# A change to a kernel

A Trainium2 kernel in raw Bass. Each change is traced through the code before it is run; then its result is given, and at the end why.

## The inputs

From the reference program:

~~~python
D_MODEL = 1024
BATCH = 1
SEQ = 1024
DEPTH = 2
DEC_BATCH = 8
DEC_SEQ = 8
PAST_LEN = 1024
PAGE_SIZE = 128
N_A_LAYERS = DEPTH // 2
N_B_LAYERS = DEPTH - N_A_LAYERS
D_CONV = D_MODEL
CONV_W = 3
N_HEADS = 16
HEAD_DIM = 64
D_ATT = N_HEADS * HEAD_DIM
D_PLE = 256
Q_BLOCK = 128
EPS = 1e-6
NEG_INF = -1e30
kernel_name = "yoco_shortconv_forgetting_attention_step"
_drawn_inputs = setup_inputs
def setup_inputs(seed: int = 0) -> dict:
    key = jax.random.key(seed)
    ks = jax.random.split(key, 24)
    f32 = jnp.float32
    n_pages = PAST_LEN // PAGE_SIZE
    n_pool = (5 * DEC_BATCH * n_pages) // 4
    nrm = lambda k, shape, s: jax.random.normal(k, shape, f32) * s
    x_prompt = nrm(ks[0], (BATCH, SEQ, D_MODEL), 1.0)
    x_sample = nrm(ks[1], (DEC_BATCH, DEC_SEQ, D_MODEL), 1.0)
    p_prompt = nrm(ks[2], (DEPTH, BATCH, SEQ, D_PLE), 1.0)
    p_sample = nrm(ks[3], (DEPTH, DEC_BATCH, DEC_SEQ, D_PLE), 1.0)
    state_conv = nrm(ks[4], (N_A_LAYERS, DEC_BATCH, CONV_W - 1, D_CONV), 1.0)
    cache_k = nrm(ks[5], (n_pool, PAGE_SIZE, N_HEADS, HEAD_DIM), 1.0)
    cache_v = nrm(ks[6], (n_pool, PAGE_SIZE, N_HEADS, HEAD_DIM), 1.0)
    head_bias = 2.0 + 4.0 * jax.random.uniform(ks[7], (N_HEADS,), f32)
    cache_logf = jax.nn.log_sigmoid(head_bias + nrm(ks[8], (n_pool, PAGE_SIZE, N_HEADS), 1.0))
    page_table = jax.random.permutation(ks[9], n_pool)[:DEC_BATCH * n_pages].reshape(
        DEC_BATCH, n_pages).astype(jnp.int32)
    norm_a = 1.0 + nrm(ks[10], (N_A_LAYERS, D_MODEL), 0.02)
    w_in_a = nrm(ks[11], (N_A_LAYERS, D_MODEL, 4 * D_CONV), D_MODEL ** -0.5)
    conv_w_a = nrm(ks[12], (N_A_LAYERS, CONV_W, D_CONV), CONV_W ** -0.5)
    w_out_a = nrm(ks[13], (N_A_LAYERS, D_CONV, D_MODEL), 0.5 * D_CONV ** -0.5)
    norm_kv = 1.0 + nrm(ks[14], (D_MODEL,), 0.02)
    w_kv = nrm(ks[15], (D_MODEL, 2 * D_ATT + N_HEADS), D_MODEL ** -0.5)
    b_f = 2.0 + 4.0 * jax.random.uniform(ks[16], (N_HEADS,), f32)
    norm_b = 1.0 + nrm(ks[17], (N_B_LAYERS, D_MODEL), 0.02)
    w_in_b = nrm(ks[18], (N_B_LAYERS, D_MODEL, 2 * D_ATT), D_MODEL ** -0.5)
    w_out_b = nrm(ks[19], (N_B_LAYERS, D_ATT, D_MODEL), 0.5 * D_ATT ** -0.5)
    w_ple_proj = nrm(ks[20], (DEPTH, D_PLE, D_MODEL), 0.5 * D_PLE ** -0.5)
    w_ple_gate = nrm(ks[21], (DEPTH, D_MODEL, D_MODEL), D_MODEL ** -0.5)
    norm_f = 1.0 + nrm(ks[22], (D_MODEL,), 0.02)
    return {
        "x_prompt": x_prompt, "x_sample": x_sample, "p_prompt": p_prompt, "p_sample": p_sample,
        "state_conv": state_conv, "cache_k": cache_k, "cache_v": cache_v, "cache_logf": cache_logf,
        "page_table": page_table,
        "norm_a": norm_a, "w_in_a": w_in_a, "conv_w_a": conv_w_a, "w_out_a": w_out_a,
        "norm_kv": norm_kv, "w_kv": w_kv, "b_f": b_f,
        "norm_b": norm_b, "w_in_b": w_in_b, "w_out_b": w_out_b,
        "w_ple_proj": w_ple_proj, "w_ple_gate": w_ple_gate, "norm_f": norm_f,
    }
def setup_inputs(seed=0):
    import zlib
    import numpy as np
    out = dict(_drawn_inputs(seed))
    spreads = {}
    factors = {'norm_kv': 2.871, 'norm_b': 8.0, 'norm_f': 2.824}
    for name, (base, spread) in spreads.items():
        noise = np.random.default_rng([zlib.crc32(name.encode()), seed]).standard_normal(out[name].shape)
        drawn = base * np.exp(spread * noise) if base else spread * noise
        out[name] = __import__('jax').numpy.asarray(drawn.astype(out[name].dtype))
    for name, factor in factors.items():
        out[name] = (out[name] * factor).astype(out[name].dtype)
    return out
~~~

## The kernel

This version passes the check below. Parts that the changes do not touch are left out, as marked.

~~~python
from contextlib import ExitStack
import numpy as np
import concourse.bass as bass
from concourse import mybir
F32 = mybir.dt.float32
F32R = mybir.dt.float32r
BF16 = mybir.dt.bfloat16
I32 = mybir.dt.int32
ALU = mybir.AluOpType
ACT = mybir.ActivationFunctionType
AXX = mybir.AxisListType.X
P = 128
D = 1024
KC = D // P
SEQ, DB, DS = 1024, 8, 8
NS = DB * DS
TT = SEQ + NS
PLE, PC = 256, 2
H, HD = 16, 64
NPAIR = H // 2
# ... lines 21 to 24 left out
SCALE = HD ** -0.5
# ... lines 26 to 30 left out
G_A, G_KV, G_B, G_F, G_CW, G_ST, G_N = 0, 1, 2, 3, 4, 7, 24
N_A1, N_A2, N_A3, N_F, N_B1, N_B2, N_B3, N_END = 0, 32, 40, 48, 49, 81, 89, 97
# ... lines 33 to 35 left out
B_B2 = B_B1 + 96
# ... lines 37 to 47 left out
PIECES = 48
assert sum(x[1] for x in STEPS if x[0] == "D") == PIECES
P_OFF = [sum((x + 1) * P for x in range(qb)) for qb in range(2 * QG + 1)]
# ... lines 51 to 57 stand in the diff
}
START = {name: n for per in LEAD.values() for name, n in per.items()}
def f(x):
    return x.bitcast(F32)
def program(nc, a, o, d):
    es = ExitStack()
    with es:
        def sb(ctx, name, shape, dt=F32):
            return ctx.enter_context(nc.sbuf_tensor(name, shape, dt))
        def sem(name):
            return es.enter_context(nc.semaphore(name))
        raw = sb(es, "w_raw", [P, 2, KC + PC, P])
        whi = sb(es, "w_hi", [P, 2, KC + PC, P], F32R)
        wlo = sb(es, "w_lo", [P, 2, KC + PC, P], F32R)
        ident = sb(es, "ident", [P, P])
        ones = sb(es, "ones", [P, P])
        tri = sb(es, "tri", [P, P])
        identb = sb(es, "identb", [P, P], BF16)
        maskb = sb(es, "maskb", [P, P], BF16)
        same = sb(es, "same", [NS, NS])
        maskQ = sb(es, "maskQ", [NS, NS], BF16)
# ... lines 79 to 84 stand in the diff
        sl.close()
        qd = sb(es, "qd", [P, NPAIR, DB, 2 * DS])
        knT = sb(es, "knT", [P, NPAIR, NS])
        zsS = sb(es, "zsS", [P, NPAIR, NS])
        vnew = sb(es, "vnew", [NS, D])
        lfn = sb(es, "lfn", [P, 9, H])
        cn = sb(es, "cn", [NS, H])
        sh = ExitStack()
# ... lines 93 to 119 stand in the diff
        QA = sb(s1, "QA", [P, 2, SEQ], F32R)
        QB = sb(s1, "QB", [HD + AUG, 2, SEQ], F32R)
# ... lines 122 to 127 left out
        zf = sb(s1, "zf", [P, TT])
        yT = sb(s1, "yT", [P, TT])
# ... lines 130 to 157 left out
        Osb = sb(s2, "Osb", [P, 2, P])
        s2.close()
# ... lines 160 to 176 stand in the diff
        sems = {k: sem(k) for k in names}
        def loaded(n0, per=2, i=0):
            return 32 * (n0 // 2 + 1) + 16 * per * i
# ... lines 180 to 183 left out
        w_kv, w_in_b, w_out_b = wv(a["w_kv"]), wv(a["w_in_b"][0]), wv(a["w_out_b"][0])
# ... lines 185 to 194 left out
        o_yp = o["y_prompt"][0].rearrange("(t p) c -> p t c", p=P)
        o_ys = o["y_sample"].rearrange("b t c -> (b t) c")
# ... lines 197 to 203 left out
        def at_pair(t, j):
            return t[:, bass.ds(j, 1)]
        @block.sync
        def _(sp):
# ... lines 208 to 210 left out
            for src, r, n in ((a["norm_a"][0:1, :], G_A, 1), (row(a["norm_kv"]), G_KV, 1),
# ... lines 212 to 214 left out
                sp.dma_start(sZ[r:r + n, 0:D], src).then_inc(sems["in_rows"], 16)
            sp.dma_start(Y[:, 4:8, 0:D], x_p[:, 4:8, :]).then_inc(sems["in_x1"], 16)
            sp.dma_start(sA[0:NS, 0:D], x_s).then_inc(sems["in_x2"], 16)
# ... lines 218 to 224 left out
            def load(n, par, src, proj=None, cols=P):
                sp.wait_ge(sems["w_split"], START["w_split"] + n - 1)
                sp.sem_inc(sems["sp_step"], 1)
                if proj is None:
                    for c in (0, 4):
                        sp.dma_start(raw[:, par, c:c + 4, 0:cols], src[:, c:c + 4, :]).then_inc(sems[f"w_in{par}"], 16)
# ... lines 231 to 238 stand in the diff
                for dst, src in ((sA[:, 0:D], p_p[r][:, 0:4, :]), (sZ[:, 0:D], p_p[r][:, 4:8, :])):
                    sp.dma_start(dst.rearrange("p (t c) -> p t c", c=PLE), src).then_inc(sems[f"ple{r}_in"], 16)
                sp.dma_start(sU[0:NS, 0:PLE], p_s[r]).then_inc(sems[f"ple{r}_in"], 16)
# ... lines 242 to 245 left out
            with sp.Fori(0, KC) as j:
                for t in range(4):
                    load(4 * j + t, t % 2, w_in_a[:, :, bass.ds(A1_COLS[t] + P * j, P)])
                    with nc.allow_non_contiguous_dma(reason="16 log forget values per row"):
                        for pg in (2 * t, 2 * t + 1):
                            sp.dma_start(at_pair(LFP[:, pg], j).rearrange("p b h -> p (b h)"), cl[page(j, pg), :]).then_inc(sems["s_logf"], 16)
            load_out(N_A2, w_out_a)
            sp.wait_ge(sems["dve_evac"], START["dve_evac"] + ED_A2)
            load_feed(N_A3, 0)
            sp.wait_ge(sems["uc_act"], 2)
            sp.dma_start(o["conv_prompt"][0, 0], sC[0:2, 0:D]).then_inc(sems["uc_out"], 16)
            sp.dma_start(o["conv_sample"][0].rearrange("b w c -> (b w) c"), sC[2:18, 0:D]).then_inc(sems["uc_out"], 16)
            with nc.allow_non_contiguous_dma(reason="the last 16 columns of w_kv"):
                load(N_F, N_F % 2, w_kv[:, :, 2 * D:2 * D + H], cols=H)
            sp.wait_ge(sems["x_sum"], START["x_sum"] + 8)
            for k in range(KC):
                sp.dma_start(d["x"][k], X[:, k, :]).then_inc(sems["x_parked"], 16)
            load(N_B1, N_B1 % 2, w_kv[:, :, 0:P])
# ... lines 264 to 279 left out
                sp.wait_ge(sems["kv_nat"], 6 * j + 3 * t + 3)
                sp.sem_inc(sems["sp_step"], 1)
                o_p, o_s = o_kv[t]
                sp.dma_start(o_p[:, :, bass.ds(P * j, P)], KN[:, 0:8, :]).then_inc(sems["kv_out"], 16)
                sp.dma_start(o_s[:, bass.ds(P * j, P)], KN[0:NS, 8, :]).then_inc(sems["kv_out"], 16)
# ... lines 285 to 301 left out
                sp.wait_ge(sems["o_done"], START["o_done"] + 4 * j + 4)
# ... lines 303 to 317 left out
            half1(NPAIR - 1, False)
            sp.wait_ge(sems["y_out"], START["y_out"] + 16 * NPAIR)
            sp.wait_ge(sems["kv_out"], START["kv_out"] + 64 * NPAIR)
# ... lines 321 to 326 stand in the diff
                    if pg == 0:
                        sp.wait_ge(sems["s_pv"], START["s_pv"] + b)
# ... lines 329 to 335 left out
                    sp.sem_inc(sems["sp_step"], 1)
                    sp.dma_start(Kr[:, pg, :], ck[rows, :]).then_inc(sems[f"k_in{pg}"], 16)
# ... lines 338 to 355 stand in the diff
        def _(g):
            g.memset(ones[:, :], 1.0)
            g.memset(ident[:, :], 0.0)
# ... lines 359 to 382 left out
            g.drain().then_inc(sems["const_ready"], 1)
            def gain(par, r, count, done=None):
# ... lines 385 to 412 left out
            for t in range(1, 4):
                gain_b1(0, t)
# ... lines 415 to 420 stand in the diff
                pe.sem_inc(sems[k], n)
            mm, tp = pe.matmul, pe.transpose
            def tile(n, par, bank, free, hr=None, k0=0, nk=KC, hi=Hhi, lo=Hlo):
                pe.wait_ge(sems["w_split"], START["w_split"] + n + 1)
# ... lines 425 to 435 left out
            pe.wait_ge(sems["const_ready"], 1)
# ... lines 437 to 440 left out
            for k in range(KC):
                for h_ in range(2):
                    if k == 0:
                        pe.wait_ge(sems[f"in_x{h_}"], 16)
                    else:
                        pe.wait_ge(sems[("x_act", "x_dve")[h_]], (k, 2 * k - 1)[h_])
                    for i in range(4):
                        last = tp(PS[:, h_, i * P:(i + 1) * P], Y[:, 4 * h_ + i, k * P:(k + 1) * P], ident[:, :])
                    last.then_inc(sems["x_turned"], 1)
# ... lines 450 to 456 stand in the diff
            with pe.Fori(0, KC) as j:
                for t in range(4):
                    free = [lambda b: pe.wait_ge(sems["dve_evac"], START["dve_evac"] + 6 * j - 3 + b + 1), lambda b: pe.wait_ge(sems["act_evac"], 6 * j + b + 1),
                            lambda b: pe.wait_ge(sems["dve_evac"], START["dve_evac"] + 6 * j + b + 1), lambda b: pe.wait_ge(sems["act_evac"], 6 * j + 3 + b + 1)][t]
                    tile(4 * j + t, t % 2, 0, free, hr=0)
            def out_tiles(n0, ed0, hr):
                with pe.Fori(0, KC // 2) as i:
                    for u in range(2):
                        tile(n0 + 2 * i + u, (n0 + u) % 2, 0,
                             lambda b: pe.wait_ge(sems["dve_evac"], START["dve_evac"] + ed0 + 6 * i + 3 * u - 3 + b + 1), hr=hr)
            def feed(r, n0, ea0, ed0, hr):
# ... lines 468 to 479 left out
                pe.wait_ge(sems["dve_evac"], START["dve_evac"] + ed0)
                with pe.Fori(0, KC // 2) as i:
                    for u in range(2):
                        n, par = n0 + 2 * i + u, (n0 + u) % 2
                        tile(n, par, 0, lambda b: pe.wait_ge(sems["act_evac"], ea0 + 6 * i + 3 * u - 3 + b + 1), hr=hr)
                        tile(n, par, 3, lambda b: pe.wait_ge(sems["dve_evac"], START["dve_evac"] + ed0 + 6 * i + 3 * u - 3 + b + 1),
                             k0=KC, nk=PC, hi=PTh, lo=PTl)
# ... lines 487 to 509 left out
            def dense_piece(j, half, p):
                i, b, k = 2 * half + p // 24, p % 24 // KC, p % KC
                g_ = 4 * j + 3 + i
                par = (N_B1 + 3 + i) % 2
                if p % 24 == 0:
                    pe.wait_ge(sems["w_split"], START["w_split"] + N_B1 + g_ + 1)
# ... lines 516 to 527 left out
                    pe.wait_ge(sems["staged"], 3 * j + (1, 3)[t])
                if i == 2:
                    pe.wait_ge(sems["kv_nat"], 6 * j + 3 * t + 1)
# ... lines 531 to 534 left out
                last.then_inc(sems["kv_turned"], 1)
# ... lines 536 to 540 left out
                    pe.wait_ge(sems["kq_lo"], 3 * j + 2 + hh)
# ... lines 542 to 555 left out
                    pe.wait_ge(sems["kv_nat"], 6 * j + 6 + 3 * hh)
                pe.wait_ge(sems["p_lo"], START["p_lo"] + 24 * j + u - 1)
# ... lines 558 to 566 left out
                    pe.wait_ge(sems["o_done"], START["o_done"] + 4 * j + 2 * hh + grp)
                    pe.wait_ge(sems["v_lo"], j + 1)
                pe.wait_ge(sems["p_lo"], START["p_lo"] + 24 * j + u + 1)
# ... lines 570 to 603 left out
            pe.wait_ge(sems["p_lo"], START["p_lo"] + 24 * NPAIR)
            pe.wait_ge(sems["o_done"], START["o_done"] + 4 * NPAIR)
# ... lines 606 to 630 left out
                pe.wait_ge(sems["s_osb"], START["s_osb"] + b)
# ... lines 632 to 654 left out
                    pe.wait_ge(sems["s_pt1"], START["s_pt1"] + 2 * b + 1 + s_)
# ... lines 656 to 665 left out
                pe.wait_ge(sems["s_osb"], START["s_osb"] + b + 1)
# ... lines 667 to 673 left out
                pe.wait_ge(sems["s_pt1"], START["s_pt1"] + 2 * b)
# ... lines 675 to 696 left out
            with pe.Fori(0, DB - 1) as b:
                sample_batch(b, True)
# ... lines 699 to 715 stand in the diff
            for k, n in LEAD["scalar"].items():
                act.sem_inc(sems[k], n)
            af = act.activation
            def w_hi(par, blocks, count=None, gained=None, nk=KC):
                if gained is None:
                    act.wait_ge(sems[f"w_in{par}"], count)
                else:
# ... lines 723 to 738 stand in the diff
                    af(rs[:, s:e], PS[:, 3 + b, 0:e - s], ACT.Sqrt, scale=1.0 / D, bias=small[:, 31:32]).then_inc(sems[f"n{r}_rt"], 1)
# ... lines 740 to 753 stand in the diff
                for t in range(4):
                    act.drain()
# ... lines 756 to 759 left out
                    if t in (0, 2):
                        act.wait_ge(sems["dve_evac"], START["dve_evac"] + 6 * j)
                        for b, (s, e) in enumerate(BLK):
                            act.wait_ge(sems["block_done"], START["block_done"] + 12 * j + 3 * t + b + 1)
                            if t == 0:
                                af(sA[:, s:e], PS[:, b, 0:e - s], ACT.Copy).then_inc(sems["act_evac"], 1)
                            else:
                                af(sZ[:, s:e], PS[:, b, 0:e - s], ACT.Silu).then_inc(sems["act_evac"], 1)
            peeled(act, KC, conv_layer)
            act.wait_ge(sems["dve_evac"], START["dve_evac"] + ED_A2)
            act.wait_ge(sems["block_done"], START["block_done"] + B_A2)
            split_hi(Y)
            def out_tiles(n0, b0):
                def body(i, last):
                    for u in range(2):
                        n = n0 + u + 1
                        if last and u == 1:
                            w_hi(n % 2, b0 + 21, loaded(n, 2, 3), nk=KC + PC)
                        else:
                            w_hi(n % 2, b0 + 6 * i + 3 * u, loaded(n, 2, i))
                peeled(act, KC // 2, body)
            def feed(r, n0, b0, ed0, next_hi):
                for g_ in range(6):
# ... lines 783 to 785 left out
                    af(PTh[:, c, h_ * 512:h_ * 512 + n], PS[:, 3 + h_, 0:n], ACT.Copy).then_inc(sems[f"ple{r}_hi"], 1)
                act.wait_ge(sems["dve_evac"], START["dve_evac"] + ed0)
                act.wait_ge(sems["block_done"], START["block_done"] + b0)
                split_hi(X)
                def body(i, last):
                    for u in range(2):
# ... lines 792 to 794 left out
                        else:
                            w_hi((n0 + u + 1) % 2, b0 + 12 * i + 6 * u, loaded(n0 + u + 1, 2, i), nk=KC + PC)
                        act.wait_ge(sems["x_sum"], START["x_sum"] + 8 * r + 2 * i + u - 1)
# ... lines 798 to 803 stand in the diff
                act.wait_ge(sems["uc_turned"], c + 1)
                af(sC[0:18, c * 512:(c + 1) * 512], PS[0:18, 6 + c, :], ACT.Copy).then_inc(sems["uc_act"], 1)
# ... lines 806 to 813 stand in the diff
            act.wait_ge(sems["x_parked"], 16 * KC)
            for b, (s, e) in enumerate(BLK):
                act.wait_ge(sems["block_done"], START["block_done"] + B_F + b + 1)
                af(fl[:, s:e], PS[0:H, b, 0:e - s], ACT.Identity, bias=bf_col[:, 0:1]).then_inc(sems["act_evac"], 1)
# ... lines 818 to 821 left out
            af(fm[:, :], fe[:, :], ACT.Ln, bias=1.0).then_inc(sems["f_ln"], 1)
# ... lines 823 to 827 left out
            def exp_scores(j, hh, qb):
                n = (qb + 1) * P
                act.wait_ge(sems["rowmax"], 16 * j + 8 * hh + qb + 1)
                af(Pb[:, P_OFF[qb]:P_OFF[qb + 1]], score_bank(qb)[:, 0:n], ACT.Exp, bias=small[:, qb:qb + 1],
                   accum_out=small[:, 8 + qb:9 + qb]).then_inc(sems["exp"], 1)
            def p_hi(j, hh, grp, kb):
# ... lines 834 to 836 left out
                act.wait_ge(sems["pv"], START["pv"] + 24 * j + u - 1)
                af(pTh[:, kb % 2, q0 * P:512], PS[:, 5 + kb % 2, q0 * P:512], ACT.Copy).then_inc(sems["p_hi"], 1)
# ... lines 839 to 845 stand in the diff
                for half in range(2):
                    af(KA[64 * half:64 * half + 64, hh, :], stK[64 * hh:64 * hh + 64, 0:SEQ], ACT.Copy)
# ... lines 848 to 851 left out
            def evacuate(j, half, i, b, attend):
                g_ = 4 * j + 3 + i
                s, e = BLK[b]
                if i == 0 and b == 0:
                    act.wait_ge(sems["o_done"], START["o_done"] + 4 * j)
                if i == 1 and b == 0 and attend:
                    act.wait_ge(sems["kq_lo"], 3 * j + 3)
                if i == 2 and b == 0 and attend:
                    act.wait_ge(sems["kv_turned"], 6 * j + 6)
                if i == 3 and b == 0:
                    act.wait_ge(sems["kq_lo"], 3 * j + 6)
                act.wait_ge(sems["block_done"], START["block_done"] + B_B1 + 3 * g_ + b + 1)
                af((zf, stK, stQ, stQ)[i][:, s:e], PS[:, b, 0:e - s], ACT.Copy,
                   scale=SCALE if i == 2 else 1.0).then_inc(sems["act_evac"], 1)
                if b < NB - 1:
# ... lines 867 to 874 stand in the diff
                    q_hi(0)
                    act.drain().then_inc(sems["kq_hi"], 1)
            leaves = [{7: (0, 0), 15: (0, 1), 23: (0, 2), 31: (1, 0), 39: (1, 1), 47: (1, 2)},
                      {7: (2, 0), 15: (2, 1), 23: (2, 2), 37: (3, 0), 39: (3, 1), 47: (3, 2)}]
            def beside(j, half, p, attend, more):
# ... lines 880 to 882 left out
                if half == 0 and p == 4 and attend:
                    act.wait_ge(sems["kv_nat"], 6 * j + 6)
                    act.wait_ge(sems["pv"], START["pv"] + 24 * j)
                    af(VS[:, :, :, 0:HD], KN[:, 0:8, :].rearrange("p t (h n) -> p t h n", h=2), ACT.Copy).then_inc(sems["v_hi"], 1)
                if half == 1 and p == 0 and more:
                    k_hi(0)
                    act.drain().then_inc(sems["kq_hi"], 1)
# ... lines 890 to 895 left out
                    act.drain().then_inc(sems["kq_hi"], 1)
# ... lines 897 to 926 left out
            def sample_batch(b, more):
# ... lines 928 to 940 left out
                for r in (0, 2, 4):
                    bank, s_, k0 = P_ROUNDS[r]
                    act.wait_ge(sems["s_back"], 5 * b + r + 1)
                    if k0 == PAGES:
                        af(PsT[0:NS, :, 8, :], PS[0:NS, bank, 0:2 * P].rearrange("p (s n) -> p s n", s=2), ACT.Copy).then_inc(sems["s_pt0"], 1)
                    else:
                        af(PsT[:, s_, k0:k0 + 4, :].rearrange("p t n -> p (t n)"), PS[:, bank, :], ACT.Copy).then_inc(sems["s_pt0"], 1)
                if more:
# ... lines 949 to 974 stand in the diff
                ve.sem_inc(sems[k], n)
            tt_, ts_, stt = ve.tensor_tensor, ve.tensor_scalar, ve.scalar_tensor_tensor
# ... lines 977 to 982 stand in the diff
                ve.wait_ge(sems["x_turned"], 3 * k + 2)
# ... lines 984 to 995 stand in the diff
                ve.drain()
            def h_lo(src, k, h0):
                ve.wait_ge(sems["h_hi"], h0 + k + 1)
                tt_(Hlo[:, k, :], src, f(Hhi[:, k, :]), ALU.subtract).then_inc(sems["h_ready"], 1)
            def normed(r, gain, h0):
                reciprocals(r)
                for k in range(KC + 1):
# ... lines 1003 to 1018 stand in the diff
                    if last and t == 3:
                        w_lo(N_A2 % 2, N_A2)
                    else:
                        w_lo((t + 1) % 2, 4 * j + t + 1)
                    ve.drain()
                    if t == 1:
                        for b, (s, e) in enumerate(BLK):
# ... lines 1026 to 1032 left out
                            ins.then_inc(sems["dve_evac"], 1)
# ... lines 1034 to 1051 left out
                    if t == 3:
                        for b, (s, e) in enumerate(BLK):
                            ve.wait_ge(sems["block_done"], START["block_done"] + 12 * j + 9 + b + 1)
                            tt_(at_pair(Y, j).rearrange("p a n -> p (a n)")[:, s:e], PS[:, b, 0:e - s], sC[:, s:e],
                                ALU.mult).then_inc(sems["dve_evac"], 1)
            peeled(ve, KC, conv_layer)
            def split_lo(src, h0):
                for k in range(KC):
                    h_lo(src[:, k, :], k, h0)
# ... lines 1061 to 1071 stand in the diff
                peeled(ve, KC // 2, body)
            def feed(r, n0, b0, ea0, h0):
                for g_ in range(6):
                    ve.wait_ge(sems[f"ple{r}_hi"], g_ + 1)
                    c, h_ = divmod(g_, 3)
                    n = 512 if h_ < 2 else NS
# ... lines 1078 to 1083 stand in the diff
                        if last and u == 1:
                            if r == 0:
                                w_lo(n % 2, N_F)
                        else:
                            w_lo(n % 2, n + 2 * i, nk=KC + PC)
                        for b, (s, e) in enumerate(BLK):
                            ve.wait_ge(sems["act_evac"], ea0 + 6 * i + 3 * u + b + 1)
                            ve.wait_ge(sems["block_done"], START["block_done"] + b0 + 12 * i + 6 * u + 3 + b + 1)
# ... lines 1092 to 1104 stand in the diff
            ve.memset(one16[:, :], 1.0)
            ve.wait_ge(sems["f_ln"], 1)
            stt(out=lfT[:, :], in0=fl[:, :], scalar=0.0, in1=fm[:, :], op0=ALU.min, op1=ALU.subtract)
# ... lines 1108 to 1118 left out
            ve.tensor_copy(lf8[:, :, :], lfn[0:NS, 8, :].unsqueeze(1).to_broadcast([NS, DB, H])).then_inc(sems["s_lf8"], 1)
# ... lines 1120 to 1135 left out
            def p_lo(j, hh, grp, kb):
# ... lines 1137 to 1140 left out
                    ALU.subtract).then_inc(sems["p_lo"], 1)
# ... lines 1142 to 1146 left out
                tt_(yT[hs, cols], yT[hs, cols], zf[hs, cols], ALU.mult).then_inc(sems["o_done"], 1)
            def keep_part(j, t, i):
                if i == 0:
                    ve.wait_ge(sems["kv_out"], START["kv_out"] + 64 * j + 32 * t)
                    if t == 0:
                        ve.wait_ge(sems["v_hi"], j)
                ve.wait_ge(sems["kv_turned"], 6 * j + 3 * t + i + 1)
                if i < 2:
                    x, n = TURN_PARTS[i][0], len(TURN_PARTS[i])
                    ve.tensor_copy(KN[:, x:x + n, :].rearrange("p t n -> p (t n)"), PS[:, 5 + i, 0:n * P]).then_inc(sems["kv_nat"], 1)
# ... lines 1157 to 1161 left out
                    ve.drain().then_inc(sems["kv_nat"], 1)
# ... lines 1163 to 1174 left out
            def beside(j, half, p, attend, more):
# ... lines 1176 to 1178 left out
                if half == 0 and p == 6 and attend:
                    ve.wait_ge(sems["v_hi"], j + 1)
                    tt_(VS[:, :, :, HD:], KN[:, 0:8, :].rearrange("p t (h n) -> p t h n", h=2),
                        f(VS[:, :, :, 0:HD]), ALU.subtract).then_inc(sems["v_lo"], 1)
                if half == 1 and p == 2 and more:
                    ve.wait_ge(sems["kq_hi"], 3 * j + 4)
                    k_lo(0)
                    ve.tensor_copy(at_pair(knT, j + 1).rearrange("p a n -> p (a n)"), stK[:, SEQ:])
                    ve.drain().then_inc(sems["kq_lo"], 1)
                if half == 1 and p == 27 and more:
                    ve.wait_ge(sems["kq_hi"], 3 * j + 5)
                    q_lo(0)
                    q_sample(j + 1, 0)
                    ve.drain().then_inc(sems["kq_lo"], 1)
                if half == 1 and p == 34 and more:
                    ve.wait_ge(sems["kq_hi"], 3 * j + 6)
                    k_lo(1)
                    q_lo(1)
# ... lines 1197 to 1209 stand in the diff
                for step in STEPS:
                    if step[0] == "S":
# ... lines 1212 to 1241 left out
            ve.wait_ge(sems["y_out"], START["y_out"] + 16 * NPAIR)
            ve.wait_ge(sems["kv_out"], START["kv_out"] + 64 * NPAIR)
# ... lines 1244 to 1247 left out
                               PS[:, 1, :].rearrange("p (i n) -> p i n", i=4)).then_inc(sems["s_kt1"], 1)
# ... lines 1249 to 1263 left out
            def sample_batch(b, more):
# ... lines 1265 to 1283 left out
                    ve.tensor_copy(PsT[:, s_, k0:k0 + 4, :].rearrange("p t n -> p (t n)"), PS[:, bank, :]).then_inc(sems["s_pt1"], 1)
# ... lines 1285 to 1290 left out
                ve.drain().then_inc(sems["s_osb"], 1)
# ... lines 1292 to 1303 left out
            ve.tensor_copy(onesr[:, :], ones[0:NS, 0:1].to_broadcast([NS, 512]))
            ve.drain()
# ... lines 1306 to 1336 stand in the diff
OUTS = [("y_prompt", (1, SEQ, D)), ("y_sample", (DB, DS, D)), ("conv_prompt", (1, 1, CW - 1, D)),
        ("k_prompt", (1, SEQ, H, HD)), ("v_prompt", (1, SEQ, H, HD)), ("logf_prompt", (1, SEQ, H)),
        ("conv_sample", (1, DB, CW - 1, D)), ("k_sample", (DB, DS, H, HD)), ("v_sample", (DB, DS, H, HD)),
# ... lines 1340 to 1359 left out
~~~

## The check

Each version is built for the chip and then run in the instruction-level simulator with its race detector on. The run must end, and the outputs must be finite and agree with the reference within bounds. A version can fail by a data race, a semaphore race, a deadlock, NaN or inf, wrong values, a read of memory that it has not written, or a refusal by the build. The simulator fills memory that was never written with NaN and refuses most reads of bytes that still belong to an earlier tile.

## Change 1, to the kernel above

~~~diff
--- before.py
+++ after.py
@@ -51,7 +51,7 @@
 P_ROUNDS = [(2, 0, 0), (3, 0, 4), (4, 0, PAGES), (5, 1, 0), (7, 1, 4)]
 LEAD = {
     "tensor": {"block_done": 6, "score": 1, "turned": 1, "pv": 1, "s_score": 2, "s_pv": 1},
-    "vector": {"w_split": 2, "x_sum": 2, "dve_evac": 6, "o_done": 1, "p_lo": 1, "s_kt1": 1, "s_pt1": 1, "s_osb": 1,
+    "vector": {"n0_acc": 2, "n1_acc": 2, "n2_acc": 2, "w_split": 2, "x_sum": 2, "dve_evac": 6, "o_done": 1, "p_lo": 1, "s_kt1": 1, "s_pt1": 1, "s_osb": 1,
                "s_out": 1},
     "scalar": {"exp": 1, "s_kt0": 1, "s_exp": 1, "s_pt0": 1},
     "sync": {"kv_out": 16, "y_out": 16},
@@ -79,6 +79,7 @@
         GT = sb(es, "GT", [P, KC, G_N])
         bf_col = sb(es, "bf_col", [H, 1])
         pt = sb(es, "pt", [1, DB * PAGES], I32)
+        rt = sb(es, "rt", [P, 9])
         small = sb(es, "small", [P, 32])
         sl = ExitStack()
         LFP = sb(sl, "LFP", [P, PAGES, DB, H])
@@ -93,27 +94,25 @@
         Hhi = sb(sh, "Hhi", [P, KC, TT], F32R)
         Hlo = sb(sh, "Hlo", [P, KC, TT], F32R)
         sa = ExitStack()
-        X = sb(sa, "X", [P, KC, TT])
-        Y = sb(sa, "Y", [P, KC, TT])
         sA = sb(sa, "scrA", [P, TT])
         sU = sb(sa, "scrU", [P, 2 + SEQ + DB * (DS + 2)])
         sC = sb(sa, "scrC", [P, TT])
         sZ = sb(sa, "scrZ", [P, TT])
         uc = sb(sa, "uc", [P, KC, 18])
-        sa.close()
-        Up = sU[:, 0:2 + SEQ]
-        Us = sU[:, 2 + SEQ:].rearrange("p (b t) -> p b t", b=DB)
-        ss, sq = sC, [sA, sZ]
-        rs = sC
+        X = sb(sa, "X", [P, KC, TT])
+        sy = ExitStack()
+        Y = sb(sy, "Y", [P, KC, TT])
+        sy.close()
         sp_ = ExitStack()
-        Xp = sb(sp_, "X_again", [P, KC, TT])
         PTh = sb(sp_, "PTh", [P, PC, TT], F32R)
         PTl = sb(sp_, "PTl", [P, PC, TT], F32R)
         sg = sb(sp_, "sg", [P, 2, TT])
         sp_.close()
-        pn = sA
-        pn2 = sZ
-        pnS = sU
+        sa.close()
+        Up = sU[:, 0:2 + SEQ]
+        Us = sU[:, 2 + SEQ:].rearrange("p (b t) -> p b t", b=DB)
+        ss, rs = sC, sC
+        sq = [[sU[:, 0:TT], sZ[:, :]], [sA[:, :], sZ[:, :]], [sA[:, :], sZ[:, :]]]
         s1 = ExitStack()
         KA = sb(s1, "KA", [P, 2, SEQ], F32R)
         KB = sb(s1, "KB", [HD + AUG, 2, SEQ], F32R)
@@ -160,17 +159,19 @@
         PS = es.enter_context(nc.psum_tensor("PS", [P, 8, 512], F32))
         flat = PS[:, :, :].rearrange("p b n -> p (b n)")
         S = flat[:, 3 * 512:6 * 512]
+        def y_rows(tt):
+            return Y[:, tt, 0:D] if tt < 8 else sU[0:NS, 0:D]
         def score_bank(qb):
             return PS[:, 3 + qb % 2, :] if qb < 4 else S
         names = (
             "const_ready sp_step in_rows in_x0 in_x1 in_x2 w_in0 w_in1 w_gained w_hi w_split block_done act_evac dve_evac "
             "h_hi h_ready g_turned g_ready x_turned x_act x_dve x_sum x_parked x_back y_back y_merged out_dma "
             "uc_turned uc_act uc_out f_raw f_abs f_exp f_ln f_lf f_turned f_nat f_aug f_augdma "
-            "staged kv_turned kv_nat kv_out kq_hi kq_lo v_hi v_lo z_exp z_done y_used "
+            "staged kv_turned kv_nat kv_out kq_hi kq_lo v_hi v_lo z_done "
             "score rowmax exp rinv p_begun p_norm turned p_hi p_lo pv o_up o_done y_out "
             "s_table s_logf s_rest s_lf8 s_cn s_cnsb s_restsb s_restout s_restin qd_zero s_prep s_kturn s_kt0 s_kt1 s_score "
             "s_all s_max s_exp s_back s_pt0 s_pt1 s_pv s_osb s_yturn s_out aug_in0 aug_in1 "
-                        "y_norm y_turned y_act y_dve y_dma0 y_dma1").split()
+                        "y_norm y_turned y_act y_dve y_dma y_sq y_root y_inv").split()
         names += [f"{k}{i}" for i in range(PAGES) for k in ("k_in", "v_in")]
         names += [f"n{r}_{k}" for r in range(3) for k in ("sq", "acc", "ps", "rt", "tmp")]
         names += [f"ple{r}_{k}" for r in range(2) for k in ("in", "turned", "hi", "lo")]
@@ -231,8 +232,8 @@
                 else:
                     sp.dma_start(raw[:, par, 0:KC, :], src).then_inc(sems[f"w_in{par}"], 16)
                     sp.dma_start(raw[:, par, KC:, :], proj).then_inc(sems[f"w_in{par}"], 16)
-            def load_out(n0, w):
-                with sp.Fori(0, KC // 2) as i:
+            def load_out(n0, w, first=0):
+                with sp.Fori(first, KC // 2) as i:
                     for u in range(2):
                         load(n0 + 2 * i + u, (n0 + u) % 2, w[:, :, bass.ds(2 * P * i + P * u, P)])
             def load_feed(n0, r):
@@ -321,6 +322,11 @@
             sp.dma_start(f(RT[:, :, :]), d["rest"]).then_inc(sems["s_restin"], 16)
             for pg in range(PAGES):
                 sp.dma_start(Kr[:, pg, :], ck[page(0, pg), :]).then_inc(sems[f"k_in{pg}"], 16)
+            for u in range(2):
+                load(N_B2 + u, (N_B2 + u) % 2, w_out_b[:, :, P * u:P * u + P])
+            sp.wait_ge(sems["o_done"], START["o_done"] + 4 * NPAIR)
+            for k in range(KC):
+                sp.dma_start(Y[:, k, 0:SEQ], d["y"][k]).then_inc(sems["y_back"], 16)
             def value_pages(b):
                 for pg in range(PAGES):
                     rows = page(b, pg)
@@ -338,18 +344,14 @@
             value_pages(DB - 1)
             sp.wait_ge(sems["s_out"], START["s_out"] + DB)
             for k in range(KC):
-                sp.dma_start(Y[:, k, 0:SEQ], d["y"][k]).then_inc(sems["y_back"], 16)
-            for k in range(KC):
                 sp.dma_start(X[:, k, :], d["x"][k]).then_inc(sems["x_back"], 16)
-            load_out(N_B2, w_out_b)
+            load_out(N_B2, w_out_b, 1)
             load_feed(N_B3, 1)
             for tt in range(9):
-                n = P if tt < 8 else NS
                 sp.wait_ge(sems["y_act"], tt + 1)
                 sp.wait_ge(sems["y_dve"], tt + 1)
-                sp.dma_start(o_yp[:, tt, :] if tt < 8 else o_ys, Y[0:n, tt % 2, 0:D]).then_inc(sems[f"y_dma{tt % 2}"], 16)
-            sp.wait_ge(sems["y_dma0"], 80)
-            sp.wait_ge(sems["y_dma1"], 64)
+                sp.dma_start(o_yp[:, tt, :] if tt < 8 else o_ys, y_rows(tt)).then_inc(sems["y_dma"], 16)
+            sp.wait_ge(sems["y_dma"], 16 * 9)
             sp.wait_ge(sems["out_dma"], 32)
             sp.wait_ge(sems["uc_out"], 32)
         @block.gpsimd
@@ -415,6 +417,9 @@
             with g.Fori(0, NPAIR - 1) as j:
                 iteration(j, True)
             iteration(NPAIR - 1, False)
+            for k in range(KC):
+                g.wait_ge(sems["n2_sq"], k + 1)
+                g.tensor_scalar(X[:, k, :], X[:, k, :], GT[:, k, G_F:G_F + 1], 1.0, ALU.mult, ALU.mult).then_inc(sems["y_norm"], 1)
         @block.tensor
         def _(pe):
             for k, n in LEAD["tensor"].items():
@@ -450,7 +455,7 @@
                 pe.wait_ge(sems["in_x2"], 16) if k == 0 else pe.wait_ge(sems["x_dve"], 2 * k)
                 tp(PS[:, 2, 0:NS], sA[0:NS, k * P:(k + 1) * P], ident[0:NS, 0:NS]).then_inc(sems["x_turned"], 1)
             def norm_sum(r):
-                pe.wait_ge(sems[f"n{r}_acc"], KC - 1)
+                pe.wait_ge(sems[f"n{r}_acc"], START[f"n{r}_acc"] + KC)
                 for b, (s, e) in enumerate(BLK):
                     mm(PS[:, 3 + b, 0:e - s], ones[:, :], ss[:, s:e], start=True, stop=True).then_inc(sems[f"n{r}_ps"], 1)
             norm_sum(0)
@@ -699,17 +704,21 @@
             sample_batch(DB - 1, False)
             out_tiles(N_B2, ED_B2, 32)
             feed(1, N_B3, EA_B3, ED_B3, 40)
-            norm_sum(2)
-            pe.wait_ge(sems["y_norm"], KC)
             pe.wait_ge(sems["dve_evac"], START["dve_evac"] + ED_END)
             pe.wait_ge(sems["act_evac"], EA_END)
+            pe.wait_ge(sems["n2_acc"], START["n2_acc"] + KC)
+            for tt in range(9):
+                n = P if tt < 8 else NS
+                last = mm(PS[0:n, 7, tt:tt + 1], ss[:, tt * P:tt * P + n], ones[:, 0:1], start=True, stop=True)
+            last.then_inc(sems["y_sq"], 1)
+            pe.wait_ge(sems["y_norm"], KC)
             for tt in range(9):
                 n = P if tt < 8 else NS
                 for c in range(2):
-                    if tt:
-                        pe.wait_ge(sems[("y_act", "y_dve")[c]], tt)
+                    if tt >= 2:
+                        pe.wait_ge(sems[("y_act", "y_dve")[c]], tt - 1)
                     for i in range(4):
-                        last = tp(PS[0:n, c, i * P:(i + 1) * P], X[:, 4 * c + i, tt * P:tt * P + n], ident[:, :])
+                        last = tp(PS[0:n, 2 * (tt % 2) + c, i * P:(i + 1) * P], X[:, 4 * c + i, tt * P:tt * P + n], ident[:, :])
                     last.then_inc(sems["y_turned"], 1)
         @block.scalar
         def _(act):
@@ -723,16 +732,19 @@
                     act.wait_ge(sems["w_gained"], gained)
                 act.wait_ge(sems["block_done"], START["block_done"] + blocks)
                 af(whi[:, par, 0:nk, :], raw[:, par, 0:nk, :], ACT.Copy).then_inc(sems["w_hi"], 1)
-            for k in range(KC):
-                act.wait_ge(sems["x_turned"], 3 * k + 1)
-                af(X[:, k, 0:512], PS[:, 0, :], ACT.Copy).then_inc(sems["x_act"], 1)
+            def square(r, k, par):
+                act.wait_ge(sems[f"n{r}_acc"], START[f"n{r}_acc"] + k - 1)
+                af(sq[r][par], at_pair(X, k).rearrange("p a n -> p (a n)"), ACT.Square).then_inc(sems[f"n{r}_sq"], 1)
+            act.wait_ge(sems["const_ready"], 1)
+            for k in range(KC + 1):
+                if k < KC:
+                    act.wait_ge(sems["x_turned"], 3 * k + 1)
+                    af(X[:, k, 0:512], PS[:, 0, :], ACT.Copy).then_inc(sems["x_act"], 1)
+                    act.drain()
+                if k:
+                    act.wait_ge(sems["x_dve"], 2 * k)
+                    square(0, k - 1, (k - 1) % 2)
             w_hi(0, -3, loaded(0))
-            def squares(r, x_ok):
-                for k in range(KC):
-                    x_ok(k)
-                    if k >= 3:
-                        act.wait_ge(sems[f"n{r}_acc"], k - 2)
-                    af(ss[:, :] if k == 0 else sq[k % 2][:, :], X[:, k, :], ACT.Square).then_inc(sems[f"n{r}_sq"], 1)
             def roots(r):
                 for b, (s, e) in enumerate(BLK):
                     act.wait_ge(sems[f"n{r}_ps"], b + 1)
@@ -740,14 +752,10 @@
             def normed_hi(r):
                 for k in range(KC):
                     act.wait_ge(sems[f"n{r}_tmp"], k + 1)
-                    af(Hhi[:, k, :], sq[k % 2][:, :], ACT.Copy).then_inc(sems["h_hi"], 1)
+                    af(Hhi[:, k, :], sq[r][k % 2], ACT.Copy).then_inc(sems["h_hi"], 1)
             def split_hi(src):
                 for k in range(KC):
                     af(Hhi[:, k, :], src[:, k, :], ACT.Copy).then_inc(sems["h_hi"], 1)
-            act.wait_ge(sems["const_ready"], 1)
-            act.wait_ge(sems["x_turned"], 3 * KC)
-            act.drain()
-            squares(0, lambda k: act.wait_ge(sems["x_dve"], 2 * k + 2))
             roots(0)
             normed_hi(0)
             def conv_layer(j, last):
@@ -798,6 +806,8 @@
                         for b, (s, e) in enumerate(BLK):
                             act.wait_ge(sems["block_done"], START["block_done"] + b0 + 12 * i + 6 * u + b + 1)
                             af(sg[:, u, s:e], PS[:, b, 0:e - s], ACT.Sigmoid).then_inc(sems["act_evac"], 1)
+                        act.wait_ge(sems["x_sum"], START["x_sum"] + 8 * r + 2 * i + u + 1)
+                        square(r + 1, 2 * i + u, u)
                 peeled(act, KC // 2, body)
             out_tiles(N_A2, B_A2)
             for c in range(2):
@@ -806,8 +816,6 @@
             act.drain()
             feed(0, N_A3, B_A3, ED_A3, lambda blocks: w_hi(N_F % 2, blocks, gained=1))
             act.drain()
-            act.wait_ge(sems["uc_out"], 32)
-            squares(1, lambda k: act.wait_ge(sems["x_sum"], START["x_sum"] + k + 1))
             roots(1)
             act.wait_ge(sems["block_done"], START["block_done"] + B_F)
             normed_hi(1)
@@ -839,7 +847,7 @@
             def o_up(j, hh, grp):
                 act.wait_ge(sems["pv"], START["pv"] + 24 * j + 12 * hh + (4, 12)[grp])
                 if hh == 0 and grp == 0:
-                    act.wait_ge(sems["z_done"], j + 1)
+                    act.wait_ge(sems["y_out"], START["y_out"] + 16 * j)
                 hs = slice(64 * hh, 64 * hh + 64)
                 af(yT[hs, 512 * grp:512 * grp + 512], PS[64:128, 7, :], ACT.Copy).then_inc(sems["o_up"], 1)
             def k_hi(hh):
@@ -867,8 +875,7 @@
                     return
                 if i == 0:
                     act.drain()
-                    act.wait_ge(sems["y_out"], START["y_out"] + 16 * j)
-                    af(yT[:, :], zf[:, :], ACT.Exp, scale=-1.0).then_inc(sems["z_exp"], 1)
+                    af(zf[:, :], zf[:, :], ACT.Silu).then_inc(sems["z_done"], 1)
                 else:
                     act.drain().then_inc(sems["staged"], 1)
                 if i == 2:
@@ -949,26 +956,25 @@
                     keep_keys(b + 1, 2)
             for pg in range(3):
                 keep_keys(0, pg)
+            w_hi(N_B2 % 2, B_B2 - 3, loaded(N_B2))
             with act.Fori(0, DB - 1) as b:
                 sample_batch(b, True)
             sample_batch(DB - 1, False)
             act.drain()
             act.wait_ge(sems["y_back"], 16 * KC)
             act.wait_ge(sems["y_merged"], 1)
-            w_hi(N_B2 % 2, B_B2 - 3, loaded(N_B2))
             split_hi(Y)
             out_tiles(N_B2, B_B2)
             feed(1, N_B3, B_B3, ED_B3, None)
             act.drain()
-            squares(2, lambda k: act.wait_ge(sems["x_sum"], START["x_sum"] + 8 + k + 1))
-            roots(2)
-            act.drain()
+            act.wait_ge(sems["y_sq"], 1)
+            for n, c in ((P, slice(0, 8)), (NS, slice(8, 9))):
+                af(rt[0:n, c], PS[0:n, 7, c], ACT.Sqrt, scale=1.0 / D, bias=small[0:n, 31:32]).then_inc(sems["y_root"], 1)
+            act.wait_ge(sems["y_inv"], 1)
             for tt in range(9):
                 n = P if tt < 8 else NS
                 act.wait_ge(sems["y_turned"], 2 * tt + 1)
-                if tt >= 2:
-                    act.wait_ge(sems[f"y_dma{tt % 2}"], 16 * (tt // 2))
-                af(Y[0:n, tt % 2, 0:512], PS[0:n, 0, :], ACT.Copy).then_inc(sems["y_act"], 1)
+                af(y_rows(tt)[:, 0:512], PS[0:n, 2 * (tt % 2), :], ACT.Copy, scale=rt[0:n, tt:tt + 1]).then_inc(sems["y_act"], 1)
         @block.vector
         def _(ve):
             for k, n in LEAD["vector"].items():
@@ -977,6 +983,11 @@
             def w_lo(par, n, nk=KC):
                 ve.wait_ge(sems["w_hi"], n + 1)
                 tt_(wlo[:, par, 0:nk, :], raw[:, par, 0:nk, :], f(whi[:, par, 0:nk, :]), ALU.subtract).then_inc(sems["w_split"], 1)
+            def add_square(r, k, par):
+                ve.wait_ge(sems[f"n{r}_sq"], k + 1)
+                tt_(ss[:, :], ss[:, :], sq[r][par], ALU.add)
+                ve.drain().then_inc(sems[f"n{r}_acc"], 1)
+            ve.memset(ss[:, :], 0.0)
             ve.wait_ge(sems["g_turned"], 1)
             ve.tensor_copy(GT[:, :, :].rearrange("p k n -> p (k n)"), PS[:, 7, 0:KC * G_N]).then_inc(sems["g_ready"], 1)
             for k in range(KC):
@@ -984,12 +995,10 @@
                 ve.tensor_copy(X[:, k, 512:SEQ], PS[:, 1, :]).then_inc(sems["x_dve"], 1)
                 ve.wait_ge(sems["x_turned"], 3 * k + 3)
                 ve.tensor_copy(X[:, k, SEQ:], PS[:, 2, 0:NS]).then_inc(sems["x_dve"], 1)
+                if k:
+                    add_square(0, k - 1, (k - 1) % 2)
+            add_square(0, KC - 1, 1)
             w_lo(0, 0)
-            def sum_squares(r):
-                for k in range(1, KC):
-                    ve.wait_ge(sems[f"n{r}_sq"], k + 1)
-                    tt_(ss[:, :], ss[:, :], sq[k % 2][:, :], ALU.add).then_inc(sems[f"n{r}_acc"], 1)
-                    ve.drain()
             def reciprocals(r):
                 ve.wait_ge(sems[f"n{r}_rt"], NB)
                 ve.reciprocal(rs[:, :], rs[:, :])
@@ -1003,16 +1012,15 @@
                     ve.drain()
                     if k < KC:
                         if gain is None:
-                            tt_(sq[k % 2][:, :], X[:, k, :], rs[:, :], ALU.mult).then_inc(sems[f"n{r}_tmp"], 1)
+                            tt_(sq[r][k % 2], X[:, k, :], rs[:, :], ALU.mult).then_inc(sems[f"n{r}_tmp"], 1)
                         else:
-                            stt(out=sq[k % 2][:, :], in0=X[:, k, :], scalar=GT[:, k, gain:gain + 1], in1=rs[:, :],
+                            stt(out=sq[r][k % 2], in0=X[:, k, :], scalar=GT[:, k, gain:gain + 1], in1=rs[:, :],
                                 op0=ALU.mult, op1=ALU.mult).then_inc(sems[f"n{r}_tmp"], 1)
                     if k:
                         ve.drain()
-                        h_lo(sq[(k - 1) % 2][:, :], k - 1, h0)
+                        h_lo(sq[r][(k - 1) % 2], k - 1, h0)
             ve.memset(Up[:, 0:2], 0.0)
             ve.drain()
-            sum_squares(0)
             normed(0, G_A, 0)
             def conv_layer(j, last):
                 for t in range(4):
@@ -1061,11 +1069,13 @@
             def add_x(m, ps_, s, e):
                 x = at_pair(X, m).rearrange("p a n -> p (a n)")[:, s:e] if not isinstance(m, int) else X[:, m, s:e]
                 return tt_(x, x, ps_, ALU.add)
-            def out_tiles(n0, b0):
+            def out_tiles(n0, b0, x_back=False):
                 def body(i, last):
                     for u in range(2):
                         n = n0 + u + 1
                         w_lo(n % 2, n + 2 * i, nk=KC + PC if last and u == 1 else KC)
+                        if x_back:
+                            ve.wait_ge(sems["x_back"], 32 * i + 16 * u + 16)
                         for b, (s, e) in enumerate(BLK):
                             ve.wait_ge(sems["block_done"], START["block_done"] + b0 + 6 * i + 3 * u + b + 1)
                             add_x(2 * i + u, PS[:, b, 0:e - s], s, e).then_inc(sems["dve_evac"], 1)
@@ -1078,6 +1088,10 @@
                     tt_(PTl[:, c, h_ * 512:h_ * 512 + n], PS[:, 3 + h_, 0:n], f(PTh[:, c, h_ * 512:h_ * 512 + n]),
                         ALU.subtract).then_inc(sems[f"ple{r}_lo"], 1)
                 split_lo(X, h0)
+                if r == 0:
+                    ve.wait_ge(sems["uc_out"], 32)
+                ve.memset(ss[:, :], 0.0)
+                ve.drain()
                 def body(i, last):
                     for u in range(2):
                         n = n0 + u + 1
@@ -1092,13 +1106,13 @@
                             tt_(sg[:, u, s:e], sg[:, u, s:e], PS[:, 3 + b, 0:e - s], ALU.mult).then_inc(sems["dve_evac"], 1)
                         ve.drain()
                         add_x(2 * i + u, sg[:, u, :], 0, TT).then_inc(sems["x_sum"], 1)
+                        add_square(r + 1, 2 * i + u, u)
                 peeled(ve, KC // 2, body)
             split_lo(Y, 8)
             out_tiles(N_A2, B_A2)
             ve.drain()
             feed(0, N_A3, B_A3, EA_A3, 16)
             ve.drain()
-            sum_squares(1)
             normed(1, None, 24)
             ve.wait_ge(sems["f_raw"], 1)
             stt(out=fu[:, :], in0=fl[:, :], scalar=-1.0, in1=fl[:, :], op0=ALU.mult, op1=ALU.min).then_inc(sems["f_abs"], 1)
@@ -1197,13 +1211,7 @@
                     q_sample(j + 1, 1)
                     ve.drain().then_inc(sems["kq_lo"], 1)
                 if half == 0 and attend and p == 25:
-                    ve.wait_ge(sems["z_exp"], j + 1)
-                    ts_(yT[:, :], yT[:, :], 1.0, None, ALU.add)
-                    ve.drain()
-                    ve.reciprocal(yT[:, :], yT[:, :])
-                    ve.drain()
-                    tt_(zf[:, :], zf[:, :], yT[:, :], ALU.mult)
-                    ve.drain().then_inc(sems["z_done"], 1)
+                    ve.wait_ge(sems["z_done"], j + 1)
                     ve.tensor_copy(at_pair(zsS, j).rearrange("p a n -> p (a n)"), zf[:, SEQ:])
             def half_pair(j, half, more):
                 p = 0
@@ -1306,31 +1314,26 @@
             prepare(0)
             for pg in range(3):
                 keep_keys(0, pg)
+            w_lo(N_B2 % 2, N_B2)
             with ve.Fori(0, DB - 1) as b:
                 sample_batch(b, True)
             sample_batch(DB - 1, False)
             ve.drain()
             ve.tensor_copy(Y[:, :, SEQ:], zsS[:, :, :])
             ve.drain().then_inc(sems["y_merged"], 1)
-            w_lo(N_B2 % 2, N_B2)
             split_lo(Y, 32)
-            ve.wait_ge(sems["x_back"], 16 * KC)
-            out_tiles(N_B2, B_B2)
+            out_tiles(N_B2, B_B2, x_back=True)
             ve.drain()
             feed(1, N_B3, B_B3, EA_B3, 40)
             ve.drain()
-            sum_squares(2)
-            reciprocals(2)
-            ve.drain()
-            for k in range(KC):
-                stt(out=X[:, k, :], in0=X[:, k, :], scalar=GT[:, k, G_F:G_F + 1], in1=rs[:, :],
-                    op0=ALU.mult, op1=ALU.mult).then_inc(sems["y_norm"], 1)
+            ve.wait_ge(sems["y_root"], 2)
+            ve.reciprocal(rt[:, 0:8], rt[:, 0:8])
+            ve.reciprocal(rt[0:NS, 8:9], rt[0:NS, 8:9])
+            ve.drain().then_inc(sems["y_inv"], 1)
             for tt in range(9):
                 n = P if tt < 8 else NS
                 ve.wait_ge(sems["y_turned"], 2 * tt + 2)
-                if tt >= 2:
-                    ve.wait_ge(sems[f"y_dma{tt % 2}"], 16 * (tt // 2))
-                ve.tensor_copy(Y[0:n, tt % 2, 512:D], PS[0:n, 1, :]).then_inc(sems["y_dve"], 1)
+                ts_(y_rows(tt)[:, 512:D], PS[0:n, 2 * (tt % 2) + 1, :], rt[0:n, tt:tt + 1], None, ALU.mult).then_inc(sems["y_dve"], 1)
 INS = ["x_prompt", "x_sample", "p_prompt", "p_sample", "state_conv", "cache_k", "cache_v", "cache_logf",
        "page_table", "norm_a", "w_in_a", "conv_w_a", "w_out_a", "norm_kv", "w_kv", "b_f", "norm_b",
        "w_in_b", "w_out_b", "w_ple_proj", "w_ple_gate", "norm_f"]
~~~

### Trace

1. The hunks in order.
- `LEAD` gains `n0_acc`, `n1_acc`, `n2_acc`, 2 each.
- New `rt [P, 9]`.
- Layout: `sA, sU, sC, sZ, uc, X`, then `Y`; `PTh, PTl, sg` overlay `Y`. `sq` becomes a list per norm, with `sq[0][0] = sU[:, 0:TT]`.
- `y_rows`, and new semaphore names.
- `load_out` gains `first`.
- Sync: early `N_B2` loads, an early `Y` restore, one `y_dma`.
- Pool scales `X` by the final gain.
- PE: new `norm_sum` count, row sums in bank 7, transposes over banks 0 to 3.
- ACT: `square` merged into the producing loops, early `w_hi`, Silu on `zf`, row scaling by `rt`.
- DVE: `add_square`, `x_back` waited per chunk, Silu chain removed, reciprocals of `rt`.

2. Space and overlays. `rt` adds 36 bytes. `PTh + PTl + sg` is 3 x 8704 = 26112 bytes, within `Y`'s 34816. `Y` starts at least 4352 + 4424 + 4352 + 4352 + 576 + 34816 = 52872 bytes after the `sa` base. What the attention and sample tiles put there is left out, so the early restore of `Y` cannot be checked fully. Its printed guard is `sp.wait_ge(sems["o_done"], START["o_done"] + 4 * NPAIR)`. Nothing printed contradicts it.

3. Accumulation counts. `square` waits `START + k - 1` on `n{r}_acc`, where START is 2. At k=0 the wait is 1, and the lead meets it. At k=2 it is 3, one finished add, so the buffer of k=0 has been consumed. At k=7 it is 8, six adds, so k=5 has been consumed. `norm_sum` waits 2 + 8 = 10, all adds. `add_square` puts its increment on a drain after the add. The counts agree.

4. First norm's scratch. `sA` holds the sample rows and `sZ` the gain rows. ACT first writes `sZ` at k=1, after `x_dve` reaches 4; DVE raises `x_dve` only after `g_turned`, so PE has read the gain rows. `sA` is no longer used for r=0. Using `sU` in its place raises a question: what else lives in `sU` at that time?

5. `Up = sU[:, 0:2 + SEQ]`, and DVE still runs `ve.memset(Up[:, 0:2], 0.0)`, `ve.drain()`, `normed(0, G_A, 0)` in that order. In `normed(0, ...)` even k executes `stt(out=sq[r][k % 2], ...)`, so k=0, 2, 4, 6 write `sU[:, 0:1088]`, columns 0 and 1 included. After k=6 those columns hold normalised tokens 0 and 1 of chunk 6. The old `sq` was `[sA, sZ]`, which left the two zeros alone. `Up`'s two leading columns are the prompt convolution's history, and no printed line zeroes them again; lines 1034 to 1051 of the conv body are left out. On the printed lines the first two prompt positions receive nonzero history: finite, wrong values.

6. `feed` clears `ss`, which is `sC`. For r=0 it waits `uc_out` at 32, so the DMAs out of `sC` have landed. `sq[1]` and `sq[2]` use `sA` and `sZ`, which carried the PLE rows. `PTh` and `PTl` are filled from the transposes of those rows before the loop, so the squares come after the reads.

7. Is Pool's in-place scaling safe? It waits `n2_sq >= k + 1`, raised when ACT's square has read `X[:, k, :]`. The square itself waited `x_sum`, so the residual add is done. PE waits `y_norm` at 8 before transposing. Operands are SBUF only, which Pool may access. This closes.

8. Final row sums. PE waits `ED_END`, `EA_END` and `n2_acc` at 10 before writing bank 7; one `y_sq` increment on the last matmul covers all nine. ACT takes two square roots, `y_root` reaches 2, DVE inverts and drains into `y_inv`. For tt=2 PE reuses banks 0 and 1 after `y_act` and `y_dve` reach 1; for tt=8 it waits 7, which frees tt=6's banks. ACT reads even banks and DVE odd ones. `y_dma` is waited only at its full 144, when no other increment can remain.

9. Early weights. `load(N_B2 + 1)` waits 2 + 90 - 1 = 91 on `w_split`, 89 real splits, through tile 88. They exist before the sample phase, so no cycle arises. `load_out(..., 1)` continues at tiles 91 and 92.

10. Silu. ACT now writes `zf` in place and raises `z_done`; DVE waits `j + 1` before reading it. The `y_out` wait that protected `yT` moved into `o_up` with the same value. Closed.

11. `x_back`. Sync issues eight DMAs back to back, each `X[:, k, :]` with `.then_inc(sems["x_back"], 16)`, and no wait between them. DVE formerly waited for 128. Now it waits `32 * i + 16 * u + 16`: 16 for chunk 0, 32 for chunk 1, 80 for chunk 4, 128 only for chunk 7. Does 16 mean that chunk 0 has landed?

12. No. The Trainium skill's DMA page says that a semaphore counts up to 16 engines that finish independently, and that with two DMAs in flight on one semaphore a wait for 16(k+1) can pass on the later DMA's early increments. With eight in flight, 16 may be made of pieces of chunks 0 to 7. Issue from one queue does not help: the same page says completion is not FIFO per issuing engine.

13. Could another wait order it? DVE's `block_done` wait concerns Y's projection, which depends on `y_back` and weights and not on `x_back`. `add_x` then reads and writes `X[:, 0, s:e]` while its DMA may still be writing. The code elsewhere avoids this shape: `k_in` has one semaphore per page, and the old `y_dma0`/`y_dma1` kept one transfer in flight per semaphore. The partial wait is met by differing increments.

14. Weighing. Two faults stand: the lost zeros of step 5, which show only when outputs are compared, and the `x_back` waits of steps 11 to 13, which a detector reports during the run, before any comparison. The forecast is a semaphore race at `x_back`, with wrong values the next likeliest outcome if the detector lets it through.

Verdict before the run: it fails with a semaphore race (chance of passing: 3 in 100).

### Result

The version deadlocked.

~~~text
DeadlockException: Deadlock detected!
simulate(): machine quiescent with 12 timeline(s) still parked — deadlock:
  Core 0: SP waits for DVE, DVE waits for SP.
  The program has branches, so an instruction said to be still to come may never run.
  Core 0: SP is stuck at I-417 (EventSemaphore, just before kernel.py:233): w_split (Sem110) is 43 and must be >= 44. DVE I-6929 (TensorTensor, kernel.py:985) would add 1, but comes 5 instructions after I-6917, where DVE is stuck; 19 more instructions would add to it.
  Core 0: DVE is stuck at I-6917 (Memset, kernel.py:1093): uc_out (Sem129) is 0 and must be >= 32. SP I-427 (DMACopy, kernel.py:257) would add 16, but comes 6 instructions after I-417, where SP is stuck; 1 more instruction would add to it.
  Core 0: PL is stuck at I-1430 (TensorTensor, kernel.py:389): w_in0 (Sem106) is 704 and must be >= 800.
~~~

## Trying a fix

SP needs `w_split` 44 and reads 43; the add belongs to DVE, parked at the new `ve.memset(ss[:, :], 0.0)` with `uc_out` 0 of 32. With lead 2, 43 means tiles 0 to 40 are split, so `load_feed(N_A3, 0)` cannot load tile 43; SP's `uc_out` copies follow it. Step 6's new wait closes the cycle. Placing the copies before `load_feed` would also deadlock: `uc_act` follows ACT's `w_hi` for tile 40, loaded there. The repair must issue them outside SP's load order; ACT, which fills `sC`, can. Two further faults are mended: step 5's lost zeros, by clearing `Up` after `normed(0, G_A, 0)`, and steps 11 to 13's `x_back`, by keeping one transfer in flight, since the runtime loop index cannot choose a semaphore.

~~~diff
--- before.py
+++ after.py
@@ -254,7 +254,4 @@
             sp.wait_ge(sems["dve_evac"], START["dve_evac"] + ED_A2)
             load_feed(N_A3, 0)
-            sp.wait_ge(sems["uc_act"], 2)
-            sp.dma_start(o["conv_prompt"][0, 0], sC[0:2, 0:D]).then_inc(sems["uc_out"], 16)
-            sp.dma_start(o["conv_sample"][0].rearrange("b w c -> (b w) c"), sC[2:18, 0:D]).then_inc(sems["uc_out"], 16)
             with nc.allow_non_contiguous_dma(reason="the last 16 columns of w_kv"):
                 load(N_F, N_F % 2, w_kv[:, :, 2 * D:2 * D + H], cols=H)
@@ -345,4 +342,6 @@
             sp.wait_ge(sems["s_out"], START["s_out"] + DB)
             for k in range(KC):
+                if k:
+                    sp.wait_ge(sems["x_back"], 16 * k)
                 sp.dma_start(X[:, k, :], d["x"][k]).then_inc(sems["x_back"], 16)
             load_out(N_B2, w_out_b, 1)
@@ -815,4 +814,7 @@
                 af(sC[0:18, c * 512:(c + 1) * 512], PS[0:18, 6 + c, :], ACT.Copy).then_inc(sems["uc_act"], 1)
             act.drain()
+            act.wait_ge(sems["uc_act"], 2)
+            act.dma_start(o["conv_prompt"][0, 0], sC[0:2, 0:D]).then_inc(sems["uc_out"], 16)
+            act.dma_start(o["conv_sample"][0].rearrange("b w c -> (b w) c"), sC[2:18, 0:D]).then_inc(sems["uc_out"], 16)
             feed(0, N_A3, B_A3, ED_A3, lambda blocks: w_hi(N_F % 2, blocks, gained=1))
             act.drain()
@@ -1020,7 +1022,8 @@
                         ve.drain()
                         h_lo(sq[r][(k - 1) % 2], k - 1, h0)
+            normed(0, G_A, 0)
+            ve.drain()
             ve.memset(Up[:, 0:2], 0.0)
             ve.drain()
-            normed(0, G_A, 0)
             def conv_layer(j, last):
                 for t in range(4):
~~~

ACT's copies need only `uc_act`, so DVE reaches 32 without SP and the loads continue. `uc_out` still totals 32 for SP's last wait. Each `x_back` transfer starts after the counted ones, which makes DVE's partial waits sound. `Up` is cleared after its last scratch read. The remaining risk is the early restore of `Y` over tiles whose layout is left out, and other users of the moved scratch; passing is somewhat more likely than not. Chance of passing: 62 in 100.

The patched version passed the check.

The run confirms that the deadlock is gone; the three mends passed together, so neither the `Up` nor the `x_back` hunk is proven alone, and the patched version was not run on a chip. The patch cures the cycle and keeps the early clear of `ss`. It gives up the overlap of the eight `x_back` transfers and orders SP's later `N_B2` loads after the first seven. DVE's `out_tiles` could instead wait for all eight. The repair did not have to leave SP's queue: with its loop peeled, the copies could also stand inside `load_feed(N_A3, 0)` after tile 42, whose load needs no split behind DVE's wait. Nor do ACT's copies do without SP altogether: ACT's `w_hi` for tile 40, which SP loads, stands ahead of them, but no load that needs a split behind DVE's wait does.

## Why change 1 failed

The rule comes from the code and message: each queue sits at its wait, and each waits for an instruction behind the other's wait. The kernel before the change waited `uc_out` on ACT after `feed(0, ...)`, so no split that SP needs before those DMAs depended on it. Pool's shortage is probably a consequence. A chip would hang too, since the semaphore cycle is in the program.

The trace in hindsight. Step 6 stopped short: "For r=0 it waits `uc_out` at 32, so the DMAs out of `sC` have landed." It asked what the wait protects, never who satisfies it. The printed SP code puts those DMAs after `load_feed(N_A3, 0)`, and `N_F` = 48 shows that this stage covers tiles 40 to 47. With `load`'s `w_split` wait and `w_lo` inside `body`, the cycle could be counted before the run.

Step 9 tested for a cycle on the early `N_B2` loads only. Its numbers are also wrong, because it took `N_B2` for 89, which is `N_B3`: with `N_B2` = 81, `load(N_B2 + 1)` waits 2 + 82 - 1 = 83, which is 81 splits, through tile 80, and `load_out(..., 1)` continues at tiles 83 and 84. Its finding of no cycle there is not affected.

Step 14 misranked: the `x_back` wait comes long after `feed(0, ...)`, so it could not be met first. As faults, steps 5 and 11 to 13 hold up on the printed code but were not run alone; step 5 also rests on lines 1034 to 1051, left out, not clearing `Up` again. The patched version has neither: it clears `Up` after `normed(0, G_A, 0)`, and SP issues each `x_back` transfer only after the earlier ones have been counted in full.

To carry over. When a wait is added, or moved to another engine or earlier on a queue, find the instructions that raise its semaphore and list every wait ahead of them on their own queues, then check that none needs, directly or through other queues, work now behind that wait.
